# A change to a kernel

A Trainium2 kernel in Tile. Each change is traced through the code before it is run; then its result is given, and at the end why.

## The inputs

From the reference program:

~~~python
D_MODEL = 1024
BATCH = 1
SEQ = 512
DEPTH = 1
D_MIX = 2 * D_MODEL
D_ML = D_MIX // 2
N_ML_HEADS = 4
ML_HEAD_DIM = D_ML // N_ML_HEADS
QK_CONV = 4
ML_CHUNK = 128
D_CV = D_MIX - D_ML
CV_KERNEL = 31
N_IN = 2 * D_ML + D_ML + D_ML + 2 * N_ML_HEADS + 2 * D_CV
D_FF = ((8 * D_MODEL // 3 + 127) // 128) * 128
FFN_KERNEL = 3
N_MOD = 6
EPS = 1e-6
kernel_name = "hymba_style_mlstm_conformer_convffn_block"
_drawn_inputs = setup_inputs
def setup_inputs(seed: int = 0) -> dict:
    key = jax.random.key(seed)
    ks = jax.random.split(key, 24)
    def nrm(k, shape, scale):
        return jax.random.normal(k, shape, jnp.float32) * scale
    def gain(k, shape):
        return 1.0 + nrm(k, shape, 0.05)
    Ly = DEPTH
    fbias = jnp.linspace(3.0, 6.0, N_ML_HEADS, dtype=jnp.float32)[None, :] + nrm(ks[9], (Ly, N_ML_HEADS), 0.1)
    return {
        "x": nrm(ks[0], (BATCH, SEQ, D_MODEL), 1.0),
        "c": nrm(ks[1], (BATCH, D_MODEL), 1.0),
        "ada_w": nrm(ks[2], (Ly, D_MODEL, N_MOD * D_MODEL), 0.5 * D_MODEL ** -0.5),
        "ada_b": nrm(ks[3], (Ly, N_MOD * D_MODEL), 0.02),
        "mix_pre_g": gain(ks[4], (Ly, D_MODEL)),
        "mix_post_g": gain(ks[5], (Ly, D_MODEL)),
        "w_in": nrm(ks[6], (Ly, D_MODEL, N_IN), D_MODEL ** -0.5),
        "qk_conv_w": nrm(ks[7], (Ly, QK_CONV, 2 * D_ML), QK_CONV ** -0.5),
        "qk_conv_b": nrm(ks[8], (Ly, 2 * D_ML), 0.02),
        "igate_b": nrm(ks[10], (Ly, N_ML_HEADS), 0.1),
        "fgate_b": fbias,
        "ml_norm_g": gain(ks[11], (Ly, D_ML)),
        "cv_dw_w": nrm(ks[12], (Ly, CV_KERNEL, D_CV), CV_KERNEL ** -0.5),
        "cv_dw_b": nrm(ks[13], (Ly, D_CV), 0.02),
        "cv_ln_g": gain(ks[14], (Ly, D_CV)),
        "cv_ln_b": nrm(ks[15], (Ly, D_CV), 0.02),
        "w_out": nrm(ks[16], (Ly, D_MIX, D_MODEL), D_MIX ** -0.5),
        "ffn_pre_g": gain(ks[17], (Ly, D_MODEL)),
        "ffn_post_g": gain(ks[18], (Ly, D_MODEL)),
        "ffn_up": nrm(ks[19], (Ly, D_MODEL, 2 * D_FF), D_MODEL ** -0.5),
        "ffn_conv_w": nrm(ks[20], (Ly, FFN_KERNEL, 2 * D_FF), FFN_KERNEL ** -0.5),
        "ffn_conv_b": nrm(ks[21], (Ly, 2 * D_FF), 0.02),
        "ffn_down": nrm(ks[22], (Ly, D_FF, D_MODEL), D_FF ** -0.5),
    }
def setup_inputs(seed=0):
    import zlib
    import numpy as np
    out = dict(_drawn_inputs(seed))
    spreads = {}
    factors = {'mix_pre_g': 3.764,
     'mix_post_g': 3.507,
     'qk_conv_b': 64.0,
     'igate_b': 200.0,
     'ml_norm_g': 5.96,
     'cv_dw_b': 6.54,
     'cv_ln_g': 4.35,
     'cv_ln_b': 22.314,
     'ffn_pre_g': 3.004,
     'ffn_post_g': 3.99,
     'ffn_conv_b': 7.391}
    for name, (base, spread) in spreads.items():
        noise = np.random.default_rng([zlib.crc32(name.encode()), seed]).standard_normal(out[name].shape)
        drawn = base * np.exp(spread * noise) if base else spread * noise
        out[name] = __import__('jax').numpy.asarray(drawn.astype(out[name].dtype))
    for name, factor in factors.items():
        out[name] = (out[name] * factor).astype(out[name].dtype)
    return out
~~~

## The kernel

This version passes the check below. Parts that the changes do not touch are left out, as marked.

~~~python
from contextlib import ExitStack, contextmanager
import numpy as np
import concourse.bass as bass
import concourse.tile as tile
from concourse import mybir
from concourse._compat import with_exitstack
from concourse.masks import make_identity
F32 = mybir.dt.float32
F32R = mybir.dt.float32r
BF16 = mybir.dt.bfloat16
AF = mybir.ActivationFunctionType
ALU = mybir.AluOpType
PSUM = bass.MemoryType.PSUM
P = 128
D = 1024
T = 512
KT = D // P
NT = T // P
H = 4
DH = 256
DFF = 2816
NF = DFF // P
# ... lines 23 to 30 left out
RAWS = 2
VEC = {}
# ... lines 33 to 43 left out
def decoder_layer(ctx, tc, w_glu0, x, xT, c, adaT, vecs, w_glu, w_qko, w_v0, w_v, w_out, w_up, w_down, out):
    nc = tc.nc
    V, S, G, PE = nc.vector, nc.scalar, nc.gpsimd, nc.tensor
    const = ctx.enter_context(tc.tile_pool(name="const", bufs=1))
    slots = ctx.enter_context(tc.tile_pool(name="slots", bufs=SLOTS))
    wpool = ctx.enter_context(tc.tile_pool(name="wpool", bufs=WSLOTS))
    raws = ctx.enter_context(tc.tile_pool(name="raws", bufs=RAWS))
    upool = ctx.enter_context(tc.tile_pool(name="upool", bufs=1))
    dram = ctx.enter_context(tc.tile_pool(name="dram", bufs=1, space=bass.MemoryType.DRAM))
    adas = ctx.enter_context(tc.tile_pool(name="adas", bufs=ADAS))
    vpool = ctx.enter_context(tc.tile_pool(name="vpool", bufs=2))
    cvs = ctx.enter_context(tc.tile_pool(name="cvs", bufs=CVS))
    small = ctx.enter_context(tc.tile_pool(name="small", bufs=6))
    psum = ctx.enter_context(tc.tile_pool(name="psum", bufs=1, space=PSUM))
    @contextmanager
    def in_order():
# ... lines 60 to 64 left out
        for ins in traced[a:]:
            if ins.engine in (V.engine, S.engine, G.engine):
# ... lines 67 to 70 left out
    def slot(name, dt=F32):
        return slots.tile([P, T], dt, tag="t", name=name)
    def mmbank(name):
        return psum.tile([P, T], F32, tag="mm", bufs=4, name=name)
    def atbank(name):
        return psum.tile([P, T], F32, tag="at", bufs=2, name=name)
# ... lines 77 to 79 left out
    def cvbank(name):
        return cvpool[0].tile([P, T], F32, tag="cv", name=name)
    ident = const.tile([P, P], F32, name="ident")
    make_identity(nc, ident)
    ones = const.tile([P, P], F32, name="ones")
    V.memset(ones, 1.0)
    tri = const.tile([P, P], F32, name="tri")
    G.affine_select(out=tri, in_=ones, pattern=[[1, P]], compare_op=ALU.is_ge, fill=0.0, base=0, channel_multiplier=-1)
    cmask = const.tile([P, P], F32, name="cmask")
    V.memset(cmask, 0.0)
    G.affine_select(out=cmask, in_=cmask, pattern=[[1, P]], compare_op=ALU.is_ge, fill=1e30, base=0, channel_multiplier=-1)
    zero = const.tile([P, 1], F32, name="zero")
    V.memset(zero, 0.0)
    mhalf = const.tile([P, NT], F32, name="mhalf")
    V.memset(mhalf, -0.5)
    vec = const.tile([P, NVEC], F32, name="vec")
    cb = const.tile([P, D], F32, name="cb")
# ... lines 97 to 99 left out
    xn = [[slot(f"xn{tt}_{hf}") for hf in range(2)] for tt in range(NT)]
# ... lines 101 to 112 left out
    first_silu = const.tile([P, 1], F32, name="first_silu")
    S.activation(first_silu, zero, AF.Silu)
    mod = const.tile([P, 48], F32, name="mod")
# ... lines 116 to 128 left out
    def w_split(src, name, pool=None, tag="w", eng=None):
# ... lines 130 to 134 left out
        (eng or G).tensor_tensor(out=lo[:, :n], in0=src, in1=hi[:, :n].bitcast(F32), op=ALU.subtract)
        return hi, lo
    def w_load(view, name, pool=None, tag="w"):
        n = view.shape[1]
        r = raws.tile([P, 2048], F32, tag="raw", name=name)
# ... lines 140 to 145 left out
    def mm3(ps, a, b, start, stop):
        PE.matmul(ps, a[0], b[0], start=start, stop=False)
        PE.matmul(ps, a[0], b[1], start=False, stop=False)
        PE.matmul(ps, a[1], b[0], start=False, stop=stop)
    def colsum(acc, n, name):
        ps = atbank(name)
# ... lines 152 to 154 left out
    def bcast(col, n, name, bank=atbank):
        ps = bank(name)
# ... lines 157 to 159 left out
    def rms_bcast(ps, n, scale, name, bank=atbank):
# ... lines 161 to 164 left out
        G.tensor_tensor(out=r[:, :m], in0=t[:, :m], in1=mhalf[:, :m], op=ALU.pow)
# ... lines 166 to 170 left out
    def first_load(k):
        r = raws.tile([P, 2048], F32, tag="raw", name=f"ada{k}")
        for i in range(2):
            nc.sync.dma_start(r[:, i * D : (i + 1) * D], adaT[k][:, i * D : (i + 1) * D])
        first.append(r)
# ... lines 176 to 179 left out
    xjunks = [slot(f"xjunk{hf}") for hf in range(2)]
    TURNED = KT // 2
    def x_turn(tt, xs):
        dg = slot(f"dg{tt}")[:, :P]
# ... lines 184 to 187 left out
    xT_ps = [mmbank(f"xT{j}") for j in range(TURNED)]
    rb_ps = atbank("rb")
    last = None
    for tt in range(NT):
        if tt == 2:
            bp1 = const.tile([P, KT], F32, name="bp1")
            V.tensor_scalar(out=bp1, in0=vcols("ada_b", 0, 2 * KT).rearrange("p (j two) -> p j two", two=2)[:, :, 0], scalar1=1.0, scalar2=None,
                            op0=ALU.add)
            g32 = const.tile([P, KT], F32, name="g32")
# ... lines 197 to 200 left out
        if tt == 1:
            S.activation(cb, cps, AF.Silu)
            cspool.__exit__(None, None, None)
            cvpool.append(ctx.enter_context(tc.tile_pool(name="cvpool", bufs=2, space=PSUM)))
# ... lines 205 to 208 left out
        G.tensor_tensor(out=last[:, 1:], in0=last[:, :1], in1=mhalf[:, :1], op=ALU.pow)
    x_turn(NT - 1, last)
    rb = slot("rb_s")
    part = {}
    def ada_sum(k, i):
        if i == 0:
            part[k] = small.tile([P, 2], F32, tag="adap", name=f"adap{k}")
        junk = small.tile([P, D], BF16, tag="junk", bufs=1, name=f"junk{k}_{i}")
        V.scalar_tensor_tensor(out=junk, in0=first[k][:, i * D : (i + 1) * D], scalar=1.0, in1=cb, op0=ALU.mult, op1=ALU.mult,
                               accum_out=part[k][:, i : i + 1])
    for i in range(2):
        ada_sum(0, i)
    xr = [slot(f"xr{j}") for j in range(KT)]
# ... lines 222 to 226 left out
    def u_tiles(name):
        hi = upool.tile([P, KT, T], F32R, tag="uh", name=f"{name}h")
        lo = upool.tile([P, KT, T], F32R, tag="ul", name=f"{name}l")
        return hi, lo, [(hi[:, j, :], lo[:, j, :]) for j in range(KT)]
    _, _, u = u_tiles("u")
# ... lines 232 to 241 left out
    banks0 = [mmbank(f"glu{i}") if i < 4 else atbank(f"glu{i}") if i < 6 else cvbank(f"glu{i}") for i in range(G0)]
    def passes(wk, k, which):
        for a, b in ((0, 0), (1, 0), (0, 1)):
            for i in which:
                PE.matmul(banks0[i], blk(wk, i)[a], u[k][b], start=k == 0 and a == b, stop=False)
    for k in range(KT):
# ... lines 248 to 262 left out
        V.tensor_scalar(out=gs, in0=part[k][:, :1], scalar1=bp1[:, k : k + 1], scalar2=g32[:, k : k + 1], op0=ALU.add, op1=ALU.mult)
        V.tensor_scalar(out=sh, in0=part[k][:, 1:], scalar1=vcol("ada_b", 2 * k + 1), scalar2=None, op0=ALU.add)
# ... lines 265 to 300 left out
        else:
            for i, ps in enumerate(banks0):
                mm3(ps, blk(wk, i), u[k], False, k == KT - 1)
    opening.__exit__(None, None, None)
    for i, ps in enumerate(banks0):
# ... lines 306 to 310 left out
    def glu_gate(i):
        t = slot(f"gt{i}")
# ... lines 313 to 315 left out
    def proj(ps, pieces, off):
        for k in range(KT):
            mm3(ps, blk(pieces, off + k), u[k], k == 0, k == KT - 1)
    for i in range(G0 // 2):
        glu_gate(i)
    for i in range(G0 // 2, KT):
        glu_weights(i)
        for half in range(2):
            ps = mmbank(f"glu{i}_{half}")
# ... lines 325 to 327 left out
    cvw = const.tile([P, CK * KT], F32, name="cvw")
# ... lines 329 to 331 left out
    gz = const.tile([P, NT, 2 * H], F32, name="gz")
    GB = 2 * H
    def make_v(h):
        n = DH + (0 if h else GB)
        wv = []
        for q in range(0, KT, 4):
            r = raws.tile([P, 2048], F32, tag="raw", name=f"wv{h}_{q}")
# ... lines 339 to 343 left out
            else:
                wv += [tuple(w[:, :n] for w in w_split(r[:, i * n : (i + 1) * n], f"wv{h}_{q + i}")) for i in range(4)]
        dt = F32R if h in SPLIT else F32
        va = vpool.tile([P, 2 * T + 8], dt, tag="vh", name=f"v{h}").rearrange("p (c n) -> p c n", c=NT)
        V.tensor_copy(va[:, :, DH:], ones[:, None, :2].to_broadcast([P, NT, 2]))
        vs[h] = [va[:, cc, :] for cc in range(NT)]
        if h in SPLIT:
            vl = [slot(f"vl{h}_{i}", F32R) for i in range(2)]
            vl = [vl[cc // 2][:, (cc % 2) * DH : (cc % 2 + 1) * DH] for cc in range(NT)]
            vs[h] = [(va[:, cc, :], vl[cc]) for cc in range(NT)]
        banks = [mmbank(f"v{h}_{tt}") for tt in range(NT)]
        for tt, ps in enumerate(banks):
            ts = slice(tt * P, (tt + 1) * P)
            for k in range(KT):
                mm3(ps[:, :n], (u[k][0][:, ts], u[k][1][:, ts]), wv[k], k == 0, k == KT - 1)
            if h == 0:
                V.tensor_tensor(out=gz[:, tt, :], in0=ps[:, DH : DH + GB], in1=vcols("gate_b", 0, GB), op=ALU.add)
            S.activation(va[:, tt, :DH], ps[:, :DH], AF.Copy)
            if h in SPLIT:
                V.tensor_tensor(out=vl[tt], in0=ps[:, :DH], in1=va[:, tt, :DH].bitcast(F32), op=ALU.subtract)
            if tt > 1:
                yield
    def pair(z, hi, lo):
# ... lines 367 to 369 left out
    def conv4(ps, i, name):
        t = slot(f"{name}c")
        w = lambda tap: vcol("qk_conv_w", tap * 16 + i)
        S.activation(t, ps, AF.Identity, bias=vcol("qk_conv_b", i), scale=w(3))
# ... lines 374 to 377 left out
    ghalf = const.tile([P, KT], F32, name="ghalf")
# ... lines 379 to 383 left out
    def head_load(h):
        pieces = []
        for part in range(3):
            pieces += w_load(w_qko[3 * h + part], f"wqko{h}_{part}")
        heads[h] = (pieces, [], [], [])
    def head_proj(h, i):
        pieces, qs, ks, so = heads[h]
        ps = mmbank(f"qko{h}_{i}")
        proj(ps, pieces, i * KT)
        e = 2 * h + i % 2
        if i < 2:
            qs.append(conv4(ps, e, f"q{h}_{i}"))
        elif i < 4:
            ks.append(conv4(ps, 8 + e, f"k{h}_{i}"))
        else:
            t = slot(f"so{h}_{i}")
            S.activation(t, ps, AF.Tanh, scale=0.5)
            so.append(t)
# ... lines 402 to 404 left out
    def attention(h):
        _, qs, ks, so = heads[h]
# ... lines 407 to 409 left out
        for cc in range(NT):
            n = NS[cc]
            sp = atbank(f"s{h}_{cc}")
            for d in range(2):
                if two:
                    mm3(sp[:, :n], [z[:, cc * P : (cc + 1) * P] for z in ks[d]], [z[:, cc * P :] for z in qs[d]], d == 0, d == 1)
# ... lines 416 to 418 left out
            if two:
                E[h][cc] = pair(E[h][cc], *halves_e[cc])
# ... lines 421 to 424 left out
        hn = [slot(f"hn{h}_{i}") for i in range(2)]
        for tt in range(NT):
            o = atbank(f"o{h}_{tt}")
# ... lines 428 to 445 left out
        G.tensor_tensor(out=dm, in0=dm, in1=dm, op=ALU.mult)
        G.tensor_tensor(out=ssq, in0=ssq, in1=dm, op=ALU.add)
        G.tensor_tensor(out=fac, in0=ssq, in1=mhalf, op=ALU.pow)
# ... lines 449 to 452 left out
        for e in range(2):
            tp = atbank(f"hT{h}_{e}")
# ... lines 455 to 459 left out
            hi, lo = slot(f"hh{h}_{e}", F32R), slot(f"hl{h}_{e}", F32R)
# ... lines 461 to 464 left out
    for _ in make_v(0):
        pass
    def g16(name):
        return const.tile([P, NT, H], F32, name=name)
    fpre = gz[:, :, H : 2 * H]
    fa, fe, fu, fl, fr, lf = (g16(f"g_{i}") for i in ("fa", "fe", "fu", "fl", "fr", "lf"))
    S.activation(fa, fpre, AF.Abs)
    S.activation(fe, fa, AF.Exp, scale=-1.0)
    V.tensor_scalar(out=fu, in0=fe, scalar1=1.0, scalar2=None, op0=ALU.add)
    S.activation(fl, fu, AF.Ln)
    V.reciprocal(fr, fu)
    V.scalar_tensor_tensor(out=fa, in0=fu, scalar=-1.0, in1=fe, op0=ALU.add, op1=ALU.subtract)
    V.tensor_tensor(out=fr, in0=fr, in1=fa, op=ALU.mult)
    V.tensor_tensor(out=fl, in0=fl, in1=fr, op=ALU.subtract)
    V.scalar_tensor_tensor(out=lf, in0=fpre, scalar=0.0, in1=fl, op0=ALU.min, op1=ALU.subtract)
# ... lines 480 to 487 left out
    Ms = const.tile([P, T], F32R, name="Ms")
    V.memset(Ms.bitcast(F32), 0.0)
    rowsel = const.tile([P, H], F32R, name="rowsel")
    V.tensor_tensor(out=rowsel, in0=ident[:, :H], in1=ident[:, LOW : LOW + H], op=ALU.add)
    def make_E(h):
        mb = atbank(f"Mb{h}")
        PE.matmul(mb, rowsel[:, h : h + 1].to_broadcast([P, P]), Ms, start=True, stop=True)
        md = slot(f"Md{h}")
# ... lines 496 to 507 left out
    fps = atbank("fcum")
# ... lines 509 to 515 left out
    aps = atbank("aT")
    for tt in range(NT):
        PE.matmul(aps[:H, tt * P : (tt + 1) * P], ga[:, tt, :], ident, start=True, stop=True)
    Mr = slot("Mr")[:H, :]
# ... lines 520 to 523 left out
    mps = atbank("mtok")
# ... lines 525 to 534 left out
    gains = const.tile([P, 4 * KT], F32, name="gains")
    rows_d = [dram.tile([D], F32, tag=f"row{i}", name=f"row_d{i}") for i in range(4)]
    def send_rows(a, n, queue=nc.scalar):
        ps = mmbank(f"gT{a}") if a == KT else atbank(f"gT{a}")
        PE.transpose(ps[:n, :P], gains[:, a : a + n], ident)
        t = slot(f"gTs{a}")[:, :P]
# ... lines 541 to 543 left out
    def row(i, make, name, queue=nc.scalar):
        rows = make(name) if make is not cvtile else [make(f"{name}r{hf}") for hf in range(2)]
        for hf, r in enumerate(rows):
# ... lines 547 to 557 left out
    def token_factor(sq, name):
# ... lines 559 to 561 left out
        G.tensor_tensor(out=r, in0=t, in1=mhalf[:, :1], op=ALU.pow)
# ... lines 563 to 567 left out
    msq = const.tile([P, 2 * NT], F32, name="msq")
    def wo_rows(hf, g):
        return w_load(w_out[hf, g], f"wo{hf}_{g}")
    mixa = [mmbank(f"mixa{tt}") for tt in range(NT)]
    def mix_first(n):
# ... lines 573 to 575 left out
        for tt, ps in enumerate(mixa):
            mm3(ps, (hy[k][0][:, tok(tt)], hy[k][1][:, tok(tt)]), wo[0][n % 4], n == 0, n == 2 * KT - 1)
    ys = [None] * KT
    ysum = const.tile([P, T], F32, name="ysum")
    ysq = const.tile([P, T], F32, name="ysq")
    last_tap = [None]
    def cv_block(j, behind=None):
        tc.cur_priority += LATER
        cp = cvbank(f"cv{j}")
# ... lines 585 to 587 left out
        for d in range(1, SIDE + 1):
# ... lines 589 to 592 left out
            if side is not None:
                G.tensor_tensor(out=side[:, d:], in0=side[:, d:], in1=t[:, d:], op=ALU.add)
# ... lines 595 to 604 left out
        if side is not None:
            G.tensor_tensor(out=y, in0=y, in1=side, op=ALU.add)
        ys[j] = y
        if j:
# ... lines 609 to 613 left out
            if j > 1:
                G.tensor_tensor(out=ysq, in0=ysq, in1=dl, op=ALU.add)
            G.tensor_tensor(out=ysum, in0=mean_of, in1=y, op=ALU.add)
# ... lines 617 to 619 left out
    def norm_mean():
        tot = cvbank("ytot")
# ... lines 622 to 629 left out
    def norm_sums():
        yr.append(colsum(ysq, T, "ry_s"))
    def norm_rows():
        yb = rms_bcast(yr[0], T, 1.0 / D, "ry", cvbank)
        for j in range(KT):
            V.tensor_tensor(out=ys[j], in0=ys[j], in1=yb, op=ALU.mult)
            S.activation(ys[j], ys[j], AF.Silu, bias=vcol("cv_ln_b", j), scale=vcol("cv_ln_g", j))
            hi, lo = slot(f"yh{j}", F32R), slot(f"yl{j}", F32R)
# ... lines 638 to 640 left out
    for h in range(H - 1):
# ... lines 642 to 656 left out
        if h + 1 in SPLIT:
            for zs in heads[h + 1][1:3]:
                zs[:] = [pair(z, slot(f"qkh{h}", F32R), slot(f"qkl{h}", F32R)) for z in zs]
# ... lines 660 to 665 left out
        for _ in steps:
# ... lines 667 to 693 left out
    for _ in steps:
        pass
    spare.append(upool.tile([P, KT, T], F32, tag="ul", name="spare"))
# ... lines 697 to 703 left out
    mg = [slot(f"mg{tt}") for tt in range(NT)]
    x1 = [[slot(f"x1_{tt}_{hf}") for hf in range(2)] for tt in range(NT)]
# ... lines 706 to 710 left out
    for tt, ps in enumerate(mixa):
        V.tensor_tensor(out=mg[tt], in0=ps, in1=g1r[0], op=ALU.mult)
        sq_sum(ps, msq[:, 2 * tt : 2 * tt + 1], f"mixa{tt}")
    banks = [atbank(f"mixb{tt}") if tt < 2 else cvbank(f"mixb{tt}") for tt in range(NT)]
    for n_, k in enumerate(MIX[:KA]):
        if n_ % 4 == 0:
            wo = wo_rows(1, n_ // 4)
        for tt, ps in enumerate(banks):
            mm3(ps, (hy[k][0][:, tok(tt)], hy[k][1][:, tok(tt)]), wo[n_ % 4], n_ == 0, False)
# ... lines 720 to 723 left out
    HT = T // 2
    u2h = upool.tile([P, 2, KT, HT], F32R, tag="uh", name="u2h")
    u2l = upool.tile([P, 2, KT, HT], F32R, tag="ul", name="u2l")
    uns = {}
    def chain_sums(tt):
        ps = banks[tt]
# ... lines 730 to 734 left out
    def chain_x(tt, r):
        xsq = small.tile([P, 2], F32, tag="xsq", name=f"xsq{tt}")
        for hf, m in enumerate((mg[tt], uns[tt][1])):
            V.scalar_tensor_tensor(out=x1[tt][hf], in0=m, scalar=r, in1=x1[tt][hf], op0=ALU.mult, op1=ALU.add)
            sq_sum(x1[tt][hf], xsq[:, hf : hf + 1], f"x1_{tt}_{hf}")
        for hf, un in enumerate(uns[tt]):
            V.tensor_tensor(out=un, in0=x1[tt][hf], in1=gs2r[hf], op=ALU.mult)
        return token_factor(xsq, f"rf{tt}")
    def chain_u(tt, r):
        for hf, un in enumerate(uns[tt]):
            V.scalar_tensor_tensor(out=un, in0=un, scalar=r, in1=sh2r[hf], op0=ALU.mult, op1=ALU.add)
    turned = {}
    def turn_tile(tt):
        turned[tt] = [atbank(f"xT{tt}_{hf}") for hf in range(2)]
# ... lines 749 to 751 left out
    def turn_out(tt):
        for hf, tp in enumerate(turned[tt]):
            js = slice(NT * hf, NT * (hf + 1))
            part = tp.rearrange("p (j t) -> p j t", j=NT)
            hi, lo = (z[:, tt // 2, js, (tt % 2) * P : (tt % 2 + 1) * P] for z in (u2h, u2l))
            S.activation(hi, part, AF.Copy)
            last_lo[0] = V.tensor_tensor(out=lo, in0=part, in1=hi.bitcast(F32), op=ALU.subtract)
    def mix_last(tt, a, b):
        for n_, k in enumerate(MIX[KA:]):
            if a <= n_ < b:
                mm3(banks[tt], (hy[k][0][:, tok(tt)], hy[k][1][:, tok(tt)]), wo[n_], False, n_ == 2 * KT - KA - 1)
    def raw_up(i):
        r = raws.tile([P, 2048], F32, tag="raw", name=f"wup{i}")
# ... lines 765 to 767 left out
    def up_split(i, r, pool, tag):
        q = len(up_w[i])
        up_w[i].append(w_split(r[:, q * T : (q + 1) * T], f"wup{i}_{q * T}", pool, tag, V))
    NE = 3
    early = []
    def up_half(th, i, only=None):
        for half, ps in enumerate(early[i]):
            if only not in (None, half):
                continue
            for k in range(KT):
                mm3(ps[:, th * HT : (th + 1) * HT], blk(up_w[i], half * KT + k), (u2h[:, th, k, :], u2l[:, th, k, :]), k == 0, k == KT - 1)
    up_w = {0: w_load(w_up[0], "wup0", slots, "t")}
    raw1 = raw_up(1)
    send_rows(KT, 2 * KT, nc.sync)
    gs2r = row(1, cvtile, "gs2", nc.sync)
    sh2r = row(2, cvtile, "sh2", nc.sync)
    raw2 = raw_up(2)
    early += [[mmbank(f"up{i}_{half}") for half in range(2)] for i in range(2)]
    with in_order():
        for tt in range(3):
            mix_last(tt, 0, 2 * KT - KA)
        up_split(1, raw1, slots, "t")
        r = chain_sums(0)
        up_split(1, raw1, slots, "t")
        r = chain_x(0, r)
        chain_u(0, r)
        turn_tile(0)
        mix_last(3, 0, 7)
        r = chain_sums(1)
        up_split(1, raw1, slots, "t")
        r = chain_x(1, r)
        chain_u(1, r)
        turn_out(0)
        turn_tile(1)
        mix_last(3, 7, 2 * KT - KA)
        r = chain_sums(2)
        turn_out(1)
        r = chain_x(2, r)
        up_split(1, raw1, slots, "t")
        chain_u(2, r)
        up_half(0, 0)
        turn_tile(2)
        r = chain_sums(3)
        up_split(2, raw2, wpool, "w")
        r = chain_x(3, r)
        up_split(2, raw2, wpool, "w")
        chain_u(3, r)
        up_half(0, 1)
        up_split(2, raw2, wpool, "w")
        early.append([cvbank(f"up2_{half}") for half in range(2)])
        up_half(0, 2, 0)
        turn_tile(3)
        turn_out(2)
        up_split(2, raw2, wpool, "w")
        turn_out(3)
    up_half(0, 2, 1)
    for i in range(NE):
        up_half(1, i)
    for tt in range(NT):
        for hf in range(2):
            nc.scalar.dma_start(x1_d[tt][hf], x1[tt][hf])
    def halves(z):
        return z.rearrange("p (h t) -> p h t", h=2)
    def conv3(ps, i, name):
        t = cvtile(f"{name}c")
        w = lambda tap: vcol("ffn_conv_w", tap * 44 + i)
        S.activation(t, ps, AF.Identity, bias=vcol("ffn_conv_b", i), scale=w(2))
        for d in range(1, 3):
            V.scalar_tensor_tensor(out=t[:, d:], in0=ps[:, : T - d], scalar=w(2 - d), in1=t[:, d:], op0=ALU.mult, op1=ALU.add)
        return t
    NM = NF // 2
    g2_d = [dram.tile([P, 3 * HT], F32, tag=f"g2d{m}", name=f"g2d{m}") for m in range(NM)]
    t2_d = [dram.tile([P, T], F32, tag=f"t2d{m}", name=f"t2d{m}") for m in range(NM)]
    pairs = []
    turn, held = [], [False]
    def behind_turn(op):
        if held[0]:
            tc.add_manual_dep(op.ins, turn[-1].ins.name, mybir.DependencyInfo(mybir.DependencyClass.NoSync, mybir.DependencyReason.DATA),
                              reason="order on VectorE")
    def split(src, hi, lo):
        S.activation(hi, src, AF.Copy)
        behind_turn(V.tensor_tensor(out=lo, in0=src, in1=hi.bitcast(F32), op=ALU.subtract))
    def form_sums(m, F):
        a11, a21, a12, a22 = (F[:, b * HT : (b + 1) * HT] for b in range(4))
        s1, s2 = ysum[:, :HT], ysum[:, HT:]
        s4 = ysq[:, (m % 2) * HT : (m % 2 + 1) * HT]
        V.tensor_tensor(out=s1, in0=a21, in1=a22, op=ALU.add)
# ... lines 855 to 868 stand in the diff
    own_d = [dram.tile([P, 4 * T], F32, tag=f"own{m}", name=f"own{m}") for m in range(SPILLED)]
    B11, B21, B12, B22 = ([(u2h[:, th, kh * NT + k, :], u2l[:, th, kh * NT + k, :]) for k in range(NT)] for th, kh in ((0, 0), (0, 1), (1, 0), (1, 1)))
    tforms = {n: [] for n in ("t1", "t2", "t3", "t4")}
    def flat(z):
        return z.rearrange("p k t -> p (k t)")
    def token_forms(j):
        full = {}
        for n, th, kh in (("b12", 1, 0), ("b11", 0, 0), ("b22", 1, 1), ("b21", 0, 1)):
            ks = slice(kh * NT + 2 * j, kh * NT + 2 * j + 2)
            full[n] = slot(f"{n}_{j}")
            G.tensor_tensor(out=full[n], in0=flat(u2h[:, th, ks, :]).bitcast(F32), in1=flat(u2l[:, th, ks, :]).bitcast(F32), op=ALU.add)
        b11, b12, b21, b22 = (full[n] for n in ("b11", "b12", "b21", "b22"))
        V.tensor_tensor(out=b22, in0=b22, in1=b12, op=ALU.subtract)
        V.tensor_tensor(out=b12, in0=b12, in1=b11, op=ALU.subtract)
        V.tensor_tensor(out=b11, in0=b22, in1=b11, op=ALU.add)
        V.tensor_tensor(out=b21, in0=b21, in1=b11, op=ALU.subtract)
        for n, z in (("t1", b12), ("t3", b22), ("t2", b11), ("t4", b21)):
            hi, lo = slot(f"{n}h{j}", F32R), slot(f"{n}l{j}", F32R)
            split(z, hi, lo)
            tforms[n] += [tuple(y[:, h * HT : (h + 1) * HT] for y in (hi, lo)) for h in range(2)]
    up_raw = []
    def up_load(i, order):
        if not up_raw:
            up_raw.extend(raws.tile([P, 2048], F32, tag="raw", name=f"wups{n}") for n in range(2))
        for q in order:
            nc.sync.dma_start(quarter(up_raw[i % 2], q), quarter(w_up[i], q))
    def quarter(r, b):
        return r[:, b * T : (b + 1) * T]
    def added_split(src, name):
        hi, lo = (wpool.tile([P, T], F32R, tag="w", name=f"{name}{n}") for n in "hl")
        S.activation(hi, src, AF.Copy)
        S.activation(lo, src, AF.Copy, scale=-1.0)
        G.dma_start(lo, src, accum_op=ALU.add)
        return hi, lo
    def form_product(ps, w, b, start, stop):
        for k in range(NT):
            a = tuple(z[:, k * P : (k + 1) * P] for z in w)
            for n, (x, y) in enumerate(((a[0], b[k][0]), (a[0], b[k][1]), (a[1], b[k][0]))):
                PE.matmul(ps, x, y, start=start and k == 0 and n == 0, stop=stop and k == NT - 1 and n == 2, skip_group_check=True)
    sforms = {}
    def first_products(i):
        X, Z, W = mmbank(f"upx{i}"), mmbank(f"upz{i}"), atbank(f"upw{i}")
        w = sforms[i]
        form_product(X[:, :HT], w["p1"], B11, True, False)
        form_product(Z[:, :HT], w["p7"], tforms["t3"], True, False)
        form_product(X[:, HT:], w["p5"], tforms["t1"], False, True)
        form_product(W[:, :HT], w["p6"], tforms["t2"], True, True)
        return X, Z, W
    def between(i, X, Z, W):
        p15, u2 = slot(f"p15_{i}"), slot(f"u2_{i}")[:, :HT]
        S.activation(p15[:, HT:], X[:, HT:], AF.Copy)
        S.activation(p15[:, :HT], W[:, :HT], AF.Copy)
        V.tensor_tensor(out=u2, in0=X[:, :HT], in1=p15[:, :HT], op=ALU.add)
        V.tensor_tensor(out=Z[:, :HT], in0=Z[:, :HT], in1=u2, op=ALU.add)
        V.tensor_tensor(out=X[:, HT:], in0=X[:, HT:], in1=u2, op=ALU.add)
        V.tensor_tensor(out=Z[:, HT:], in0=Z[:, :HT], in1=p15[:, HT:], op=ALU.add)
    def last_products_up(X, Z, w):
        form_product(X[:, :HT], w["p2"], B21, False, True)
        form_product(X[:, HT:], w["p3"], B22, False, True)
        form_product(Z[:, :HT], w["p4"], tforms["t4"], False, True)
    def plain_half(ps, pieces, off):
        for k in range(KT):
            mm3(halves(ps), blk(pieces, off + k), (u2h[:, :, k, :], u2l[:, :, k, :]), k == 0, k == KT - 1)
        return ps
    def plain_unit(i):
        if i < NE:
            return early[i]
        if i < 4:
            pieces = w_load(w_up[i], f"wup{i}")
        else:
            r = raws.tile([P, 2048], F32, tag="raw", name=f"wup{i}")
            nc.sync.dma_start(r, w_up[i])
            pieces = [added_split(quarter(r, q), f"wup{i}_{q}") for q in range(4)]
        bank = cvbank if i == SUNITS[0] - 1 else mmbank
        return [plain_half(bank(f"up{i}_{half}"), pieces, half * KT) for half in range(2)]
    def unit_out(i, a, g, F):
        S.activation(g, g, AF.Silu)
        V.tensor_tensor(out=F[:, (i % 2) * T : (i % 2 + 1) * T], in0=a, in1=g, op=ALU.mult)
    def ada_fetch(i):
        r = adas.tile([P, D], F32, tag="ada", name=f"ada_{i}")
        nc.scalar.dma_start(r, adaT[i // 2][:, (i % 2) * D : (i % 2 + 1) * D])
        return r
    def ada_add(i, r):
        junk = small.tile([P, D], BF16, tag="junk", bufs=1, name=f"junk_{i}")
        V.scalar_tensor_tensor(out=junk, in0=r, scalar=1.0, in1=cb, op0=ALU.mult, op1=ALU.mult, accum_out=mod[:, i : i + 1])
    def own_out(m):
        for n, pair in enumerate(pairs[m]):
            for e, z in enumerate(pair):
                nc.scalar.dma_start(own_d[m][:, (2 * n + e) * T : (2 * n + e + 1) * T], z.bitcast(F32))
    g2 = []
    MS = SUNITS[0] // 2
    Fs = {}
    def open_F(m):
        Fs[m] = vpool.tile([P, 2 * T + 8], F32, tag="vh", name=f"F{m}")
# ... lines 963 to 969 stand in the diff
            hi, lo = wpool.tile([P, T], F32R, tag="w", name=f"{name}h"), wpool.tile([P, T], F32R, tag="w", name=f"{name}l")
            split(r[b], hi, lo)
            out[name[:2]] = (hi, lo)
        return out
    def load1(m, q=None):
        if q is None:
            r = wd_raw(m, 1)
            nc.sync.dma_start(r[:, T:], w_down[m][:, T:])
            q = [quarter(r, b) for b in range(4)]
        else:
            for b in range(1, 4):
                nc.sync.dma_start(q[b], quarter(w_down[m], b))
        loaded[m] = q
    def forms1(m):
        t3, b11, b12, b22 = loaded[m]
# ... lines 985 to 995 stand in the diff
            pa, pg = plain_unit(i)
            if m < MS - 1:
                unit_out(i, conv3(pa, i, f"fa{i}"), conv3(pg, NF + i, f"fg{i}"), Fs[m])
            elif i % 2 == 0:
                even = pa, pg
            if i in (3, 4):
                token_forms(i - 3)
        if m < MS - 1:
            form_sums(m, Fs[m])
            form_parts(m, Fs[m])
            own_out(m)
    up_load(2 * MS, (0, 2, 3, 1))
    up_load(2 * MS + 1, range(4))
    def places(i):
        return [quarter(up_raw[i % 2], q) for q in range(4)]
    def weight_form(i, name, z, how=w_split):
        sforms.setdefault(i, {})[name] = how(z, f"wup{i}_{name}")
    def value_part(i, n):
        return added_split(places(i)[n], f"wup{i}_{n}")
    with in_order():
        i = 2 * MS
        fetched = [ada_fetch(40 + n) for n in range(2)]
        a11, a12, a21, a22 = places(i)
        weight_form(i, "p1", a11)
        V.tensor_tensor(out=a11, in0=a11, in1=a21, op=ALU.subtract)
        V.tensor_tensor(out=a21, in0=a21, in1=a22, op=ALU.add)
        weight_form(i, "p7", a11)
        weight_form(i, "p5", a21)
        ea = conv3(even[0], i - 2, f"fa{i - 2}")
        V.tensor_tensor(out=a11, in0=a22, in1=a11, op=ALU.subtract)
        weight_form(i, "p6", a11)
        eg = conv3(even[1], NF + i - 2, f"fg{i - 2}")
        value = [value_part(i + 1, n) for n in range(2)]
        unit_out(i - 2, ea, eg, Fs[MS - 1])
        before = i - 1, conv3(pa, i - 1, f"fa{i - 1}"), pg
        for m in range(MS, NM):
            i, j = 2 * m, 2 * m + 1
            more_to_come = m + 1 < NM
            open_F(m)
            banks = first_products(i)
            if not more_to_come:
                for n in (1, 2):
                    load1(n, [slot(f"wd1_{n}_{b}") for b in range(4)])
            pa = plain_half(cvbank(f"up{j}_0"), value, 0)
            s4 = slot(f"s4_{m}")
            V.tensor_tensor(out=s4, in0=a12, in1=a11, op=ALU.subtract)
            weight_form(i, "p2", a12, added_split)
# ... lines 1043 to 1062 stand in the diff
                load1(0, [slot("wd1_0t"), early_raw[:, :T], early_raw[:, T:], slot("wd1_0b")])
            if m == NM - 1:
                wide = adas.tile([P, D], F32, tag="ada", name="g2r")
                g2.append(row(3, lambda n: [wide[:, :T], wide[:, T:]], "g2"))
            ada = [(40 + 2 * (m - MS) + n, fetched[n]) for n in range(2)] if m < MS + 4 else []
            if more_to_come:
                weight_form(i + 2, "p1", a11)
# ... lines 1070 to 1078 stand in the diff
                value = [value_part(j + 2, 0)]
                V.tensor_tensor(out=a11, in0=a22, in1=a11, op=ALU.subtract)
            if m - 1 < SPILLED:
                own_out(m - 1)
            X, Z, _ = banks
# ... lines 1084 to 1097 stand in the diff
                fetched = [ada_fetch(42 + 2 * (m - MS) + n) for n in range(2)]
            if m == MS + 4:
# ... lines 1100 to 1126 stand in the diff
        nc.sync.dma_start(r[:, :T], w_down[m][:, :T])
        nc.sync.dma_start(r[:, T : 2 * T], w_down[m][:, 3 * T :])
        nc.sync.dma_start(r[:, 2 * T : 3 * T], t2_d[m])
    def forms2(m):
# ... lines 1131 to 1167 stand in the diff
            for which in ("p1", "p5", "p7", "p6"):
                prod1(m, which)
    for which in ("p1", "p5", "p6", "p7"):
        for m in range(M1, NM):
            prod1(m, which)
        if which == "p1":
            sp1 = [slot(f"sp1_{q}") for q in range(2)]
            for q in range(2):
                S.activation(sp1[q], p1[q], AF.Copy)
        elif which == "p5":
            sp5 = [slot(f"sp5_{q}") for q in range(2)]
            for q in range(2):
                S.activation(sp5[q], p5[q], AF.Copy)
        elif which == "p6":
            su = [slot(f"su_{q}") for q in range(2)]
            for q in range(2):
                V.tensor_tensor(out=su[q], in0=p6[q], in1=sp1[q], op=ALU.add)
            for q in range(2):
                V.tensor_tensor(out=p5[q], in0=p5[q], in1=su[q], op=ALU.add)
        else:
            for q in range(2):
                V.tensor_tensor(out=p7[q], in0=p7[q], in1=su[q], op=ALU.add)
            for q in range(2):
                turn.append(V.tensor_tensor(out=sp5[q], in0=p7[q], in1=sp5[q], op=ALU.add))
    def prod2(m, which, q):
        a12, a22, s4 = g2[m]
        ps, form, w = {"p2": (p1, a12, "b2"), "p3": (p5, s4, "b4"), "p4": (p7, a22, "t4")}[which]
        a, b = part(form, q), w2[m][w]
        for i, (x, y) in enumerate(((a[0], b[0]), (a[0], b[1]), (a[1], b[0]))):
            PE.matmul(ps[q], x, y, start=False, stop=m == NM - 1 and i == 2, skip_group_check=True)
    for q in range(2):
        sq_sum(sp5[q], fsq[:, 2 * (2 + q) + 1 : 2 * (2 + q) + 2], f"c22_{q}")
    for q in range(2):
        V.tensor_tensor(out=sp5[q], in0=sp5[q], in1=g2r[1], op=ALU.mult)
    xrs = []
    for m in range(NM):
        if m >= G2A:
            held[0] = m > G2A
            g2[m] = forms_g2(m)
        held[0] = m >= G2A
        w2[m] = forms2(m)
        if M2 - NT <= m < M2:
            tt = m - M2 + NT
            xrs.append([cvtile(f"xr{tt}_{hf}") if tt < 2 else slot(f"xr{tt}_{hf}") for hf in range(2)])
            for hf in range(2):
                nc.sync.dma_start(xrs[tt][hf], x1_d[tt][hf])
        if m + 3 < NM:
            load2(m + 3)
        if m + 5 < NM:
            load_g2(m + 5)
        if 0 < m < M2:
            for which in ("p2", "p3", "p4"):
                for n in (0, 1) if m == 1 else (m,):
                    for q in range(2):
                        prod2(n, which, q)
    def last_products(tt):
        for which in ("p2", "p3") if tt < 2 else ("p4",):
            for m in range(M2, NM):
                prod2(m, which, tt % 2)
    def last(tt, hf):
        if tt >= 2:
            return p7[tt % 2] if hf == 0 else sp5[tt % 2]
        return (p5 if hf else p1)[tt]
    def last_square(tt, hf):
        sq_sum(last(tt, hf), fsq[:, 2 * tt + hf : 2 * tt + hf + 1], f"dn{tt}_{hf}")
    scaled = {(2 + q, 1): sp5[q] for q in range(2)}
    def last_scale(tt, hf):
        scaled[tt, hf] = m = slot(f"fo{tt}_{hf}")
        V.tensor_tensor(out=m, in0=last(tt, hf), in1=g2r[hf], op=ALU.mult)
    def last_factor(tt):
        return token_factor(fsq[:, 2 * tt : 2 * tt + 2], f"ro{tt}")
    def last_out(tt, r, hf):
        m = scaled[tt, hf]
        V.scalar_tensor_tensor(out=m, in0=m, scalar=r, in1=xrs[tt][hf], op0=ALU.mult, op1=ALU.add)
        (nc.scalar if hf else nc.sync).dma_start(out[tok(tt), hf * T : (hf + 1) * T], m)
    with in_order():
        last_products(2)
        last_products(3)
        last_square(2, 0)
        r2 = last_factor(2)
# ... lines 1248 to 1271 left out
def _layout(i):
# ... lines 1273 to 1292 left out
    parts = [vecs[n] if n in vecs else vec(f(n)[0]) for n in VEC]
# ... lines 1294 to 1296 left out
    return {
# ... lines 1298 to 1302 left out
        "vecs": c_(np.concatenate(parts, 1)),
# ... lines 1304 to 1308 left out
        "w_up": tiles(f("ffn_up")[0], [b * DFF + j * P for j in range(NF) for b in range(2)], 2),
        "w_down": c_(f("ffn_down")[0].reshape(NF // 2, 2, P, 2, T).transpose(0, 2, 1, 3, 4).reshape(NF // 2, P, 4, T)[:, :, [2, 0, 1, 3]]
                     .reshape(NF // 2, P, 2 * D)),
    }
def kernel(**inputs):
# ... lines 1314 to 1317 left out
    for name, a in _layout(inputs).items():
        arrays[f"in_{name}"] = a
        args.append(nc.dram_tensor(f"in_{name}", a.shape, mybir.dt.from_np(a.dtype), kind="ExternalInput").ap())
# ... lines 1321 to 1327 left out
~~~

## The check

Each version is built for the chip and then run in the instruction-level simulator with its race detector on. The run must end, and the outputs must be finite and agree with the reference within bounds. A version can fail by a data race, a semaphore race, a deadlock, NaN or inf, wrong values, a read of memory that it has not written, or a refusal by the build. The simulator fills memory that was never written with NaN and refuses most reads of bytes that still belong to an earlier tile. Tile gives a tile its slot at its first write; tiles of one tag take their slots in the order in which the code first writes them, while other ready work may be reordered; a deadlock over slots is found when the kernel is built. The race detector takes semaphore waits and drains, with what follows from them, as order. Queue order serves between TensorE's matmuls and transposes, except in the row-tile case below; on another engine it does not order a compute instruction's write after an earlier compute instruction's read, whatever the distance. It also counts as data races, when nothing orders them, two engines on one PSUM bank and 32-partition quadrant, reads included; two matmuls from different row tiles of one tiling mode into one bank and quadrant; and two Pool instructions in which different Q7 cores both read or both write the same 16 partitions, the cores being counted from each operand's start partition. A wait on an engine's compute instruction covers its earlier compute instructions. Most reads of SBUF or PSUM bytes last written under another tensor's name are refused, padding included.

## Change 1, to the kernel above

~~~diff
--- before.py
+++ after.py
@@ -855,14 +855,18 @@
         V.tensor_tensor(out=a21, in0=a11, in1=a21, op=ALU.subtract)
         V.tensor_tensor(out=s2, in0=s1, in1=a11, op=ALU.subtract)
         V.tensor_tensor(out=s4, in0=a12, in1=s2, op=ALU.subtract)
-    def form_parts(m, F):
+    def form_highs(m, F):
         pairs.append([(slot(f"fh{m}_{n}", F32R), slot(f"fl{m}_{n}", F32R)) for n in range(2)])
         for (hi, _), z in zip(pairs[m], (F[:, :T], ysum)):
             S.activation(hi, z, AF.Copy)
         nc.scalar.dma_start(g2_d[m][:, :T], F[:, T : 2 * T])
         nc.scalar.dma_start(g2_d[m][:, T:], ysq[:, (m % 2) * HT : (m % 2 + 1) * HT])
+    def form_lows(m, F):
         for (hi, lo), z in zip(pairs[m], (F[:, :T], ysum)):
             V.tensor_tensor(out=lo, in0=z, in1=hi.bitcast(F32), op=ALU.subtract)
+    def form_parts(m, F):
+        form_highs(m, F)
+        form_lows(m, F)
     SUNITS = tuple(range(8, NF, 2))
     SPILLED = 4
     ORDER = [*range(SPILLED, NM), *range(SPILLED)]
@@ -963,7 +967,7 @@
     w_down = [w_down[m] for m in ORDER]
     loaded = {}
     def wd_raw(m, n):
-        return raws.tile([P, 2048], F32, tag="raw", name=f"wd{n}_{m}") if m % 4 < 2 else more[:, m % 2, :]
+        return raws.tile([P, 2048], F32, tag="raw", name=f"wd{n}_{m}") if (m - 3) % 4 < 2 else more[:, m % 2, :]
     def parts(r, names):
         out = {}
         for name, b in names:
@@ -985,11 +989,42 @@
         V.tensor_tensor(out=t3, in0=b22, in1=b12, op=ALU.subtract)
         V.tensor_tensor(out=b12, in0=b12, in1=b11, op=ALU.subtract)
         V.tensor_tensor(out=b22, in0=b22, in1=b12, op=ALU.subtract)
-    def parts1(m):
-        r = loaded.pop(m)
-        w1[m] = parts(r, [(f"b1_{m}", 1), (f"t1_{m}", 2), (f"t3_{m}", 0), (f"t2_{m}", 3)])
-        nc.sync.dma_start(t2_d[m], r[3])
+    def part_b(m):
+        w1[m] = {"b1": added_split(loaded[m][1], f"b1_{m}")}
+    def parts1(m, a=0, b=3):
+        r = loaded.pop(m) if b == 3 else loaded[m]
+        names = [] if m in w1 else [(f"b1_{m}", 1)]
+        names += [(f"t1_{m}", 2), (f"t3_{m}", 0), (f"t2_{m}", 3)][a:b]
+        w1[m] = w1.get(m, {}) | parts(r, names)
+        if b == 3:
+            nc.sync.dma_start(t2_d[m], r[3])
     w1 = {}
+    again = {}
+    def reload(m):
+        again[m] = [(slot(f"fh{m}_{n}b", F32R), slot(f"fl{m}_{n}b", F32R)) for n in range(2)]
+        for n, pair in enumerate(again[m]):
+            for e, z in enumerate(pair):
+                G.dma_start(z.bitcast(F32), own_d[m][:, (2 * n + e) * T : (2 * n + e + 1) * T])
+    M1 = NM - 2
+    M2 = NM - 3
+    fsq = const.tile([P, 2 * NT], F32, name="fsq")
+    def load_g2(m):
+        nc.sync.dma_start(kept[:, m % 5, :], g2_d[ORDER[m]])
+    def part(form, q):
+        return tuple(z[:, q * P : (q + 1) * P] for z in form)
+    def halves_of(pair):
+        return [tuple(z[:, h * HT : (h + 1) * HT] for z in pair) for h in range(2)]
+    def prod1(m, which):
+        (a11, s3), (s1, s2) = (halves_of(z) for z in (pairs[ORDER[m]] if m < NM - SPILLED else again[ORDER[m]]))
+        ps, form, w = {"p1": (p1, a11, "b1"), "p5": (p5, s1, "t1"), "p7": (p7, s3, "t3"), "p6": (p6, s2, "t2")}[which]
+        for q in range(2):
+            mm3(ps[q], part(form, q), w1[m][w], m == 0, m == NM - 1)
+    def opening_products(m):
+        for which in ("p1", "p5", "p7", "p6"):
+            if m == 1 and which == "p7":
+                prod1(0, "p6")
+            if m or which != "p6":
+                prod1(m, which)
     for m in range(MS):
         open_F(m)
         for i in (2 * m, 2 * m + 1):
@@ -1043,20 +1078,22 @@
             weight_form(i, "p4", a22)
             bj, ba, bg = before
             bg = conv3(bg, NF + bj, f"fg{bj}")
-            weight_form(i, "p3", s4, added_split)
+            weight_form(i, "p3", s4)
             if more_to_come:
                 for n, q in ((i, 2), (i, 0), (j, 0), (i, 3), (j, 1), (i, 1)):
                     up_load(n + 2, (q,))
             unit_out(bj, ba, bg, Fs[m - 1])
             gate = [value_part(j, 2)]
             form_sums(m - 1, Fs[m - 1])
+            between(i, *banks)
             if not more_to_come:
                 forms1(0)
-            between(i, *banks)
             gate.append(value_part(j, 3))
             if more_to_come:
                 up_load(j + 2, (2, 3))
-            form_parts(m - 1, Fs[m - 1])
+            form_highs(m - 1, Fs[m - 1])
+            if more_to_come:
+                form_lows(m - 1, Fs[m - 1])
             if m == NM - 2:
                 send_rows(3 * KT, KT)
                 early_raw = adas.tile([P, D], F32, tag="ada", name="wd1_0")
@@ -1070,9 +1107,14 @@
                 V.tensor_tensor(out=a11, in0=a11, in1=a21, op=ALU.subtract)
                 V.tensor_tensor(out=a21, in0=a21, in1=a22, op=ALU.add)
             else:
+                part_b(0)
+            va = conv3(pa, j, f"fa{j}")
+            if not more_to_come:
                 parts1(0)
                 forms1(1)
-            va = conv3(pa, j, f"fa{j}")
+                part_b(1)
+                for n in (3, 4):
+                    load1(n)
             if more_to_come:
                 weight_form(i + 2, "p7", a11)
                 weight_form(i + 2, "p5", a21)
@@ -1084,14 +1126,14 @@
             last_products_up(X, Z, sforms[i])
             pg = plain_half(cvbank(f"up{j}_1"), gate, 0)
             vx, vz = conv3(X, i, f"fa{i}"), conv3(Z, NF + i, f"fg{i}")
+            if not more_to_come:
+                parts1(1, 0, 2)
             if more_to_come:
                 weight_form(i + 2, "p6", a11)
                 value.append(value_part(j + 2, 1))
             for n, r in ada[:1]:
                 ada_add(n, r)
             unit_out(i, vx, vz, Fs[m])
-            if not more_to_come:
-                parts1(1)
             for n, r in ada[1:]:
                 ada_add(n, r)
             if m < MS + 3:
@@ -1100,27 +1142,39 @@
                 ada_done(40, 48)
                 gain(3, 40, "ffn_post_g")
             before = j, va, pg
+        more = upool.tile([P, 2, 2048], F32, tag="uh", name="wdmore")
+        kept = upool.tile([P, 5, 3 * HT], F32, tag="ul", name="g2kept")
+        load1(5)
         bj, ba, bg = before
-        unit_out(bj, ba, conv3(bg, NF + bj, f"fg{bj}"), Fs[NM - 1])
-        form_sums(NM - 1, Fs[NM - 1])
-        form_parts(NM - 1, Fs[NM - 1])
+        bg = conv3(bg, NF + bj, f"fg{bj}")
+        p1 = [atbank(f"p1_{q}") for q in range(2)]
+        p5 = [mmbank(f"p5_{q}") for q in range(2)]
+        p6 = [cvbank(f"p6_{q}") for q in range(2)]
+        p7 = [mmbank(f"p7_{q}") for q in range(2)]
+        opening_products(0)
+        part_b(2)
+        parts1(1, 2)
+        opening_products(1)
+        forms1(2)
+        unit_out(bj, ba, bg, Fs[NM - 1])
+        parts1(2)
+        opening_products(2)
+        for m in range(3, 6):
+            forms1(m)
+            part_b(m)
+            parts1(m)
+            load1(m + 3)
+            if m == 3:
+                form_lows(NM - 2, Fs[NM - 2])
+            elif m == 4:
+                form_sums(NM - 1, Fs[NM - 1])
+                form_parts(NM - 1, Fs[NM - 1])
+            if m > 4:
+                reload(m - 5)
+                load_g2(m - 5)
+            for which in ("p1", "p5", "p7", "p6"):
+                prod1(m, which)
     g2r = g2[0]
-    def reload(m):
-        pairs.append([(slot(f"fh{m}_{n}b", F32R), slot(f"fl{m}_{n}b", F32R)) for n in range(2)])
-        for n, pair in enumerate(pairs[-1]):
-            for e, z in enumerate(pair):
-                G.dma_start(z.bitcast(F32), own_d[m][:, (2 * n + e) * T : (2 * n + e + 1) * T])
-    pairs = pairs[SPILLED:]
-    g2_d = [g2_d[m] for m in ORDER]
-    M1 = NM - 2
-    M2 = NM - 3
-    fsq = const.tile([P, 2 * NT], F32, name="fsq")
-    p1 = [atbank(f"p1_{q}") for q in range(2)]
-    p5 = [mmbank(f"p5_{q}") for q in range(2)]
-    p6 = [cvbank(f"p6_{q}") for q in range(2)]
-    p7 = [mmbank(f"p7_{q}") for q in range(2)]
-    more = upool.tile([P, 2, 2048], F32, tag="uh", name="wdmore")
-    kept = upool.tile([P, 5, 3 * HT], F32, tag="ul", name="g2kept")
     def load2(m):
         r = wd_raw(m + NM, 2)
         loaded[m] = [quarter(r, b) for b in range(3)]
@@ -1131,37 +1185,25 @@
         r = loaded.pop(m)
         behind_turn(V.tensor_tensor(out=r[2], in0=r[0], in1=r[2], op=ALU.subtract))
         return parts(r, [(f"b2_{m}", 0), (f"b4_{m}", 1), (f"t4_{m}", 2)])
-    def load_g2(m):
-        nc.sync.dma_start(kept[:, m % 5, :], g2_d[m])
     def forms_g2(m):
         r = kept[:, m % 5, :]
         h, l, s = slot(f"g2h{m}", F32R), slot(f"g2l{m}", F32R), slot(f"s4{m}", F32R)
         split(r[:, :T], h, l)
         split(r[:, T:], s[:, :HT], s[:, HT:])
         return [(h[:, :HT], l[:, :HT]), (h[:, HT:], l[:, HT:]), (s[:, :HT], s[:, HT:])]
-    def part(form, q):
-        return tuple(z[:, q * P : (q + 1) * P] for z in form)
-    def halves_of(pair):
-        return [tuple(z[:, h * HT : (h + 1) * HT] for z in pair) for h in range(2)]
-    def prod1(m, which):
-        (a11, s3), (s1, s2) = (halves_of(z) for z in pairs[m])
-        ps, form, w = {"p1": (p1, a11, "b1"), "p5": (p5, s1, "t1"), "p7": (p7, s3, "t3"), "p6": (p6, s2, "t2")}[which]
-        for q in range(2):
-            mm3(ps[q], part(form, q), w1[m][w], m == 0, m == NM - 1)
     G2A = 3
     w2, g2 = {}, {}
-    for m in range(SPILLED):
-        reload(m)
-    for m in range(NM):
-        if m > 1:
-            forms1(m)
-            parts1(m)
+    for m in range(6, NM):
+        forms1(m)
+        parts1(m)
+        if m - 5 < SPILLED:
+            reload(m - 5)
         if m + 3 < NM:
             load1(m + 3)
         else:
             load2(m + 3 - NM)
-        if m < 5:
-            load_g2(m)
+        if m < NM - 1:
+            load_g2(m - 5)
         if m >= NM - G2A:
             g2[m - NM + G2A] = forms_g2(m - NM + G2A)
         if m < M1:
~~~

### Trace

1. The diff, hunk by hunk.
- `form_parts` is split into `form_highs` (pair tiles, ScalarE highs, two DMAs to `g2_d`) and `form_lows` (VectorE lows from `F` and `ysum`).
- `wd_raw` takes a `raws` tile when `(m - 3) % 4 < 2`, else `more[:, m % 2, :]`.
- `part_b`, a staged `parts1`, `again`/`reload`, `prod1` and `opening_products` are defined early; `g2_d` and `pairs` are indexed through `ORDER`.
- Unit loop: p3 uses `w_split` in every trip; in the last trip `between` comes before `forms1(0)`, lows of m-1 are put off, `part_b(0)`, `part_b(1)` and loads 3 and 4 are added, and `parts1(1)` is cut in two.
- The tail of the `in_order` block gains `more`, `kept`, banks p1, p5, p6, p7, and products 0 to 5.
- The later loop starts at 6, with `reload(m - 5)` and `load_g2(m - 5)`.

2. Constants: `NM = 22 // 2` = 11, MS = 4, ORDER = [4..10, 0, 1, 2, 3], M1 = 9. `T` = 512, `HT` = 256.

3. Do the put-off lows of pair 9 still see their sources? `form_highs(9)` runs in trip m = 10. `form_lows(NM - 2, ...)` runs at tail m == 3. The only writer of `ysum` between would be `form_sums`, whose next call is `form_sums(NM - 1, ...)` at m == 4, after it. `Fs[9]` is one of two `vh` tiles and `Fs[10]` the other. `Fs[10]` is first written by `unit_out(i, vx, vz, Fs[m])`, which needs `Fs[8]` free; that tile's lows were formed in trip 9, where `more_to_come` holds. Nothing else in the printed tail opens a `vh` tile. The sources survive.

4. Is each pair complete before its product? Before the tail, `pairs` has entries 0..9: three from m < MS - 1, then 3..9 from trips 4..10. Product m uses ORDER[m]: products 0..4 use pairs 4..8, whose lows are done in the loop. Product 5 uses pair 9, low at m == 3. Product 6 uses pair 10, appended at m == 4. Products 7..10 use `again[0..3]`. `reload(0)` is at m = 5, `reload(1..3)` at 6, 7, 8, needed at 8, 9 and 10. Each exists in time. Their DRAM source `own_d[0..3]` was written by `own_out`, for 3 through `m - 1 < SPILLED` in trip 4.

5. Raw buffers. Loads 3 and 4: (0 and 1) < 2, so `raws`; `more` is not evaluated before it exists. Load 5 gives `more[:, 1]`, 6 gives `more[:, 0]`, 7 and 8 `raws`, 9 `more[:, 1]`, 10 `more[:, 0]`. `load1(m + 3)` follows `parts1(m)`, so load 7 comes after 3, load 8 after 4, load 9 after 5 (at m = 6), load 10 after 6. Then `load2` uses numbers 11, 12 (`raws`), 13 (`more[:, 1]`, after 9), 14 (`more[:, 0]`, after 10), 15 (`raws`, after `forms2(0)`). No live half of `more` is overwritten.

6. Can loads 3 and 4 take the two `up_raw` slots? Both `raws` slots hold `up_raw` until then. The last readers in trip 10 are p2, s4, p4 and `value_part(j, 3)`, all traced before `load1(n)`. The later a11/a22 lines stand under `more_to_come`. So the releases depend only on earlier work, and no read of `up_raw` follows.

7. `part_b` before `forms1`: for unit 2, `part_b(2)` reads `loaded[2][1]` before `forms1(2)`. `t3, b11, b12, b22 = loaded[m]` makes quarter 1 b11. The three VectorE lines write t3, b12 and b22 only. The value is the same either way, and b11 was filled by `for b in range(1, 4)`. The Trainium skill's DMA page warns about an accumulate beside another access of the same bytes: here the accumulate destination is the fresh `lo`, and its ScalarE write and matmul reads are accesses Tile tracks. Legal too: accumulation and casting belong to the GpSimd queue.

8. Staged `parts1`. Unit 1: `part_b(1)` gives b1; `parts1(1, 0, 2)` keeps `loaded[1]` and adds t1, t3; `parts1(1, 2)` pops, adds t2 and writes `t2_d[1]`. Units 0, 2, 3, 4, 5 have b1 and take [0:3]. Units 6..10 are not in `w1` and add b1. All eleven `t2_d` tiles are written once before `load2`.

9. PSUM groups. `opening_products(0)` issues p1, p5, p7; p6 is skipped. `opening_products(1)` issues p1, p5, then at p7 `prod1(0, "p6")`, p7 of 1, p6 of 1. The start at m == 0 is thus first in p6. Each of the eight tiles is a full bank of its own, so no start clears another group's bits. Every group receives products 0..10: 0, 1, 2, then 3..5, then 6..8 by `m < M1`, then 9, 10 with stop.

10. Banks. `at` has two: `upw20` is last read in `between`. `mm` has four: `upx20`/`upz20` are last read by `conv3(X...)` and `conv3(Z...)`, before p5. `cv` has two: `up21_0` is read by `va`, `up21_1` by `bg = conv3(bg, ...)`, now before the p6 tiles. Total eight, as before, and no release waits on later work.

11. Could `wpool` close a cycle under `in_order`? WSLOTS is left out. In trip 10, p2, p4, p3 and gate hold 10; b1_0 and its three forms make 18; b1_1 makes 20. If slots are short, `part_b(1)` waits for `last_products_up` or the gate matmuls. Those need p2..p4, `between`, gate and free `cv` bank, all ahead of it in order, and TensorE is not in the printed engine list of `in_order`. After that units 0 and 1 hold 14, where the old text held 16. In the tail, b1_2 and t2_1 wait at most for p1, p5, p7 of unit 0, whose inputs are ready. Units 3..5 wait only for earlier products. No cycle appears.

12. `slots`: trip 10 now gives pair 9 only two tiles instead of four. Later the four reloads no longer stand at once: 16 tiles beside 28 of pairs before, now 4 per trip after products free pairs. Demand falls. `load1(2)`'s tiles are freed by `parts1(2)`, which needs nothing later.

13. `upool`: `more` replaces `u2h` (2 × 2048 × 4 = 16384 bytes, same as `u2h`), `kept` replaces `u2l`. Their first writes, `load1(5)` and `load_g2(0)`, come after the last `form_product` and `plain_half` reads.

14. `kept`: `load_g2(0)` at 5, 1..4 at m = 6..9. `forms_g2(0..2)` at m = 8..10 follow. `load_g2(5)` re-uses index 0 afterwards. `g2_d[ORDER[6]]` = `g2_d[10]` is written at m == 4, read later.

15. Names and p3. `part` now becomes a function sooner, while `ada_sum` reads the dict `part`; the printed calls of it are in the opening, before this definition. `w_split` on `s4` computes the same hi and residue as for p1, on GpSimd from SBUF, legal. `pairs` unsliced agrees with `pairs[ORDER[m]]`.

16. Weighing: every moved read has its writer ahead of it and every product is counted once. The riskiest new access is `form_lows(NM - 2, ...)` reading `ysum` late, closed by `form_sums(NM - 1, ...)` standing under the later `elif m == 4`. What remains is a slot cycle in pools whose sizes are left out; the dependencies found all point backwards. The forecast is that the version passes.

Verdict before the run: it passes the check (chance of passing: 86 in 100).

### Result

The version passed the check. It also gave the right result on a Trainium2 chip.

## Why change 1 passed

A near version deadlocked:

~~~text
DeadlockException: Deadlock detected!
Tile s4_8_6218 (needed by I-6219, InstTensorTensor from kernel.py::1076) is waiting for a slot of tag 't' of pool 'slots' (bufs=44); all of that tag's slots are held by fh0_0_4579, fh0_1_4581, fh1_0_4714, fh1_1_4716, fh2_0_4925, fh2_1_4927, fh3_0_5269, fh3_1_5271, fh4_0_5523, fh4_1_5525, fh5_0_5773, fh5_1_5775, fh6_0_6023, fh6_1_6025, fl0_0_4580, fl0_1_4582, fl1_0_4715, fl1_1_4717, fl2_0_4926, fl2_1_4928, fl3_0_5270, fl3_1_5272, fl4_0_5524, fl4_1_5526, fl5_0_5774, fl5_1_5776, fl6_0_6024, fl6_1_6026, t1h0_4694, t1h1_4823, t1l0_4695, t1l1_4824, t2h0_4702, t2h1_4831, t2l0_4703, t2l1_4832, t3h0_46 [cut]
[cut]
~~~

From that version to this one:

~~~diff
--- before.py
+++ after.py
@@ -1016,5 +1016,5 @@
         return [tuple(z[:, h * HT : (h + 1) * HT] for z in pair) for h in range(2)]
     def prod1(m, which):
-        (a11, s3), (s1, s2) = (halves_of(z) for z in pairs[m])
+        (a11, s3), (s1, s2) = (halves_of(z) for z in (pairs[ORDER[m]] if m < NM - SPILLED else again[ORDER[m]]))
         ps, form, w = {"p1": (p1, a11, "b1"), "p5": (p5, s1, "t1"), "p7": (p7, s3, "t3"), "p6": (p6, s2, "t2")}[which]
         for q in range(2):
~~~

The riskiest spot is which pair each early product reads, because a `slots` tile stays held until its last access. `prod1` now reads `pairs[ORDER[m]] if m < NM - SPILLED else again[ORDER[m]]`. Products 0 to 6 therefore read pairs 4 to 10, and products 7 to 10 read the reloaded copies of pairs 0 to 3. The last reader of the original pairs 0 to 3 is `own_out`, so their 16 tiles are freed after the spill.

The near version read `pairs[m]`, so the originals of pairs 0 to 3 had readers in the tail. Its message shows `s4_8` waiting on tag 't' with `bufs=44`. The holders include fh and fl of pairs 0 to 6, 28 tiles. The names t1 to t3 are visible before the cut. Four token forms of four tiles each make 16, and 28 + 16 = 44. The first product comes only after the unit loop, so nothing could free a slot for trip 8.

With the right index, pairs 4 to 6 hold 12 tiles there, 28 with the forms. In the old kernel `pairs = pairs[SPILLED:]` and the appended reloads gave the same mapping. The rule, that a slot is held until its tile's last traced access, comes from the message together with the code.

The trace in hindsight. The forecast was right. Step 4 decided it: product m uses `ORDER[m]`, products 7 to 10 use `again[0..3]`, and `own_out` fills their DRAM source. One sentence of step 8 is false as written: not all eleven `t2_d` tiles are written before `load2`, since `load2(0)` runs at m = 8 while `parts1(9)` and `parts1(10)` write theirs at m = 9 and 10. What holds, and is enough, is that each `t2_d[m]` is written before its own `load2(m)`. Step 12 touched the resource that broke the near version, and found that "Demand falls". It did not count trip 8, nor say that pairs 0 to 3 are free because `own_out` is their last reader. `SLOTS` was left out, and the message now gives 44. Step 11 rested on the left-out `WSLOTS`; the pass settles that no cycle over `wpool` or `slots` exists in this build. The chip run gave the right result, so the late `ysum` read of step 3 and the p6 order of step 9 gave no visible fault there.

To carry over. When products are moved ahead of the point where the tile list was sliced and reordered, check that each index still names the same pair, and for a spilled pair the reloaded copy. Then count the pool's slots in the earlier loop as if every late reader held its tile.
